# A change to a kernel

A Trainium2 kernel in Tile. Each change is traced through the code before it is run; then its result is given, and at the end why.

## The inputs

From the reference program:

~~~python
D_MODEL = 1024
BATCH = 1
SEQ = 512
DEPTH = 2
MEM_TOKENS = 256
N_BRANCH = 4
BRANCH_DIM = 512
CONV_DIM = 512
CONV_WIDTH = 3
DSA_HEADS = 8
DSA_HEAD_DIM = 64
IDX_HEADS = 8
IDX_DIM = 64
TOPK_MAX = 256
Q_BLOCK = 128
HG_HEADS = 4
HG_DK = 128
HG_DV = 128
HG_CHUNK = 64
MEM_HEADS = 4
MEM_HEAD_DIM = 128
ROPE_THETA = 500000.0
ROT_DIM = DSA_HEAD_DIM // 4
FFN_DIM = ((8 * D_MODEL // 3 + 255) // 256) * 256
EPS = 1e-6
SPLIT_SIZES = (CONV_DIM, CONV_DIM, CONV_DIM,
               DSA_HEADS * DSA_HEAD_DIM, DSA_HEAD_DIM, DSA_HEAD_DIM,
               IDX_HEADS * IDX_DIM, IDX_DIM, IDX_HEADS,
               HG_HEADS * HG_DK, HG_HEADS * HG_DK, HG_HEADS * HG_DV, HG_HEADS * HG_DV,
               MEM_HEADS * MEM_HEAD_DIM,
               N_BRANCH * D_MODEL)
IN_COLS = sum(SPLIT_SIZES)
kernel_name = 'hybrid_gated_conv_dsa_hgrn2_mem'
_drawn_inputs = setup_inputs
def setup_inputs(seed: int = 0) -> dict:
    key = jax.random.key(seed)
    ks = jax.random.split(key, 20)
    f32 = jnp.float32
    def nrm(k, shape, scale):
        return jax.random.normal(k, shape, f32) * scale
    def gain(k, shape):
        return 1.0 + 0.02 * jax.random.normal(k, shape, f32)
    return {
        'x': nrm(ks[0], (BATCH, SEQ, D_MODEL), 1.0),
        'mem': nrm(ks[1], (BATCH, MEM_TOKENS, D_MODEL), 1.0),
        'positions': jnp.broadcast_to(jnp.arange(SEQ, dtype=jnp.int32), (BATCH, SEQ)),
        'norm_mix': gain(ks[2], (DEPTH, D_MODEL)),
        'w_in': nrm(ks[3], (DEPTH, D_MODEL, IN_COLS), D_MODEL ** -0.5),
        'conv_w': nrm(ks[4], (DEPTH, CONV_WIDTH, CONV_DIM), CONV_WIDTH ** -0.5),
        'dsa_q_norm': gain(ks[5], (DEPTH, DSA_HEAD_DIM)),
        'dsa_k_norm': gain(ks[6], (DEPTH, DSA_HEAD_DIM)),
        'hgrn_lower_bounds': nrm(ks[7], (DEPTH, HG_HEADS * HG_DK), 0.5),
        'hgrn_out_norm': gain(ks[8], (DEPTH, HG_DV)),
        'mem_norm': gain(ks[9], (D_MODEL,)),
        'mem_w_kv': nrm(ks[10], (DEPTH, D_MODEL, 2 * MEM_HEADS * MEM_HEAD_DIM), D_MODEL ** -0.5),
        'mem_q_norm': gain(ks[11], (DEPTH, MEM_HEAD_DIM)),
        'mem_k_norm': gain(ks[12], (DEPTH, MEM_HEAD_DIM)),
        'w_lift': nrm(ks[13], (DEPTH, N_BRANCH, BRANCH_DIM, D_MODEL), BRANCH_DIM ** -0.5),
        'w_out': nrm(ks[14], (DEPTH, D_MODEL, D_MODEL), D_MODEL ** -0.5),
        'norm_ffn': gain(ks[15], (DEPTH, D_MODEL)),
        'ffn_w_up': nrm(ks[16], (DEPTH, D_MODEL, 2 * FFN_DIM), D_MODEL ** -0.5),
        'ffn_w_down': nrm(ks[17], (DEPTH, FFN_DIM, D_MODEL), FFN_DIM ** -0.5),
    }
def setup_inputs(seed=0):
    import zlib
    import numpy as np
    out = dict(_drawn_inputs(seed))
    spreads = {}
    factors = {'dsa_q_norm': 8.0,
     'dsa_k_norm': 8.0,
     'hgrn_lower_bounds': 4.192,
     'hgrn_out_norm': 5.98,
     'mem_norm': 8.0,
     'mem_q_norm': 8.0,
     'mem_k_norm': 8.0,
     'norm_ffn': 2.704}
    for name, (base, spread) in spreads.items():
        noise = np.random.default_rng([zlib.crc32(name.encode()), seed]).standard_normal(out[name].shape)
        drawn = base * np.exp(spread * noise) if base else spread * noise
        out[name] = __import__('jax').numpy.asarray(drawn.astype(out[name].dtype))
    for name, factor in factors.items():
        out[name] = (out[name] * factor).astype(out[name].dtype)
    return out
~~~

## The kernel

This version passes the check below. Parts that the changes do not touch are left out, as marked.

~~~python
import math
from contextlib import ExitStack
from itertools import chain
import numpy as np
import concourse.bass as bass
import concourse.tile as tile
from concourse import mybir
from concourse.masks import make_identity
from concourse._compat import with_exitstack
F32 = mybir.dt.float32
F32R = mybir.dt.float32r
I32 = mybir.dt.int32
U8 = mybir.dt.uint8
AF = mybir.ActivationFunctionType
OP = mybir.AluOpType
AX = mybir.AxisListType
PSUM = bass.MemoryType.PSUM
P = 128
S = 512
NT = S // P
D = 1024
KD = D // P
DEPTH = 2
MEM = 256
HD = 64
ROT = 16
TOPK = 128
CH = 64
NCH = S // CH
FF = 2816
EPS = 1e-6
ROPE_THETA = 500000.0
C_AX, C_AB, C_AC, C_DQ, C_DK, C_IQ, C_IK = 0, 512, 1024, 1536, 2048, 2176, 2688
C_GQ, C_GF, C_GI, C_GG, C_MQ, C_GATE = 2760, 3272, 3784, 4296, 4808, 5320
REPL = -3.0e38
NONC = -2.0e38
# ... lines 37 to 43 stand in the diff
HB = 2
HG = ["zzzHHlHHzzzHlHHHll", "zzzHHHHlzzzHHHHlll"]
WARM = 9
LOOK = ["0011", "0011"]
N_OPS = 4
W_BUFS, RAW_BUFS, G_BUFS, PT_BUFS, PR_BUFS = 3, 4, 4, 2, 6
MV_BUFS, MP_BUFS = 1, 3
PAUSE = 6
R1, R2 = 6, 3
N_COLS = 78
def pieces(value, bits, count):
    out, rest = [], value
    for _ in range(count):
        e = math.floor(math.log2(rest))
        q = 2.0 ** (e - bits + 1)
        c = math.floor(rest / q) * q
        out.append(c)
        rest -= c
    return out + [float(np.float32(rest))]
@with_exitstack
def hybrid_trunk(ctx: ExitStack, tc: tile.TileContext, x, x_t, mem, mem_t, positions, columns, w_in,
                 dsa_q_norm, dsa_k_norm, mem_w_kv, w_lift, w_out, ffn_w_up, ffn_w_down, out):
    nc = tc.nc
    act, dve, pe, pool = nc.scalar, nc.vector, nc.tensor, nc.gpsimd
    consts = ctx.enter_context(tc.tile_pool(name="consts", bufs=1))
    start = ctx.enter_context(ExitStack())
    state = ctx.enter_context(tc.tile_pool(name="state", bufs=1))
    wpool = ctx.enter_context(tc.tile_pool(name="weights", bufs=2))
    pmm = ctx.enter_context(tc.tile_pool(name="pmm", bufs=MM_BUFS, space=PSUM))
    pat = ctx.enter_context(tc.tile_pool(name="pat", bufs=2, space=PSUM))
    sp = start.enter_context(tc.tile_pool(name="start", bufs=1))
    order = mybir.DependencyInfo(mybir.DependencyClass.NoSync, mybir.DependencyReason.DATA)
    sync = mybir.DependencyInfo(mybir.DependencyClass.Sync, mybir.DependencyReason.DATA)
    tables = {AF.Exp: "natural_log_exp_and_others", AF.Ln: "natural_log_exp_and_others",
              AF.Silu: "silu_and_others"}
    table = {"set": None, "load": None, "users": []}
    def A(dst, src, func, **kw):
        name = tables.get(func)
        if name is not None and name != table["set"]:
            load = act.preload_act_table_set(name)
            for u in table["users"]:
                tc.add_manual_dep(load.ins, u.name, order, reason="table set")
            table.update(set=name, load=load.ins, users=[])
        i = act.activation(dst, src, func, **kw)
        if name is not None:
            tc.add_manual_dep(i.ins, table["load"].name, order, reason="table set")
            table["users"].append(i.ins)
        return i
    def mm_ps():
        return pmm.tile([P, 512], F32, name="mm")
    def at_ps():
        return pat.tile([P, 512], F32, name="at", bufs=AT_BUFS)
    def tr_ps():
        return pat.tile([P, 512], F32, name="tr", bufs=TR_BUFS)
    def f(ap):
        return ap.bitcast(F32)
    consts.tile([P, 256], U8, name="spacer")
    ident = consts.tile([P, P], F32, name="ident")
    make_identity(nc, ident)
    ones_d = consts.tile([P, 1], F32, name="ones_d")
    dve.memset(ones_d, 1.0 / D)
    ones_h = consts.tile([P, P], F32, name="ones_h")
    dve.memset(ones_h, 1.0 / P)
    eps = consts.tile([P, 1], F32, name="eps")
    dve.memset(eps, EPS)
    half = consts.tile([P, 1], F32, name="half")
    dve.memset(half, -math.log(2.0))
    one = consts.tile([P, 1], F32, name="one")
    dve.memset(one, 1.0)
# ... lines 113 to 126 left out
    ps = tr_ps()
    for _ in range(WARM):
# ... lines 129 to 131 left out
    memt = sp.tile([P, KD, MEM], F32, name="memt")
# ... lines 133 to 140 left out
    def g_mix(l, c):
        return col(l * KD + c)
    def g_ffn(l, c):
        return col(16 + l * KD + c)
    def g_mem(c):
        return prm[:, N_COLS - KD + c:N_COLS - KD + c + 1]
# ... lines 147 to 151 left out
        small_loads.append(nc.gpsimd.dma_start(a, bass.AP(tensor=dsa_q_norm.tensor, offset=dsa_q_norm.offset + l * HD,
                                       ap=[[0, P], [1, HD]])))
        gq_raw.append(a)
        b = consts.tile([P, HD], F32, name=f"gk{l}")
        small_loads.append(nc.gpsimd.dma_start(b, bass.AP(tensor=dsa_k_norm.tensor, offset=dsa_k_norm.offset + l * HD,
                                       ap=[[0, P], [1, HD]])))
# ... lines 158 to 177 left out
    class Chunk:
        def __init__(self, src, kt, n):
            self.kt, self.step = kt, min(kt, 1024 // n)
            self.parts = []
            for k in range(0, kt, self.step):
                e = min(kt, k + self.step)
# ... lines 184 to 186 left out
                if isinstance(src, tuple):
                    for g in range(2):
                        nc.sync.dma_start(raw.rearrange("p k (g c) -> p k g c", g=2)[:, :, g, :],
                                          src[g][k * P:e * P].rearrange("(k p) n -> p k n", p=P))
                elif len(src.shape) == 2:
                    made = [nc.sync.dma_start(raw[:, i - k:j - k], src[i * P:j * P].rearrange("(k p) n -> p k n", p=P))
                            for i, j in (((k, k + 1), (k + 1, e)) if not raw_loads else ((k, e),))]
                    loaded[0] = made[-1]
                    raw_loads.append(loaded[0])
                    at = len(raw_loads)
                    if at < 4:
                        for i in made:
                            tc.add_manual_dep(i.ins, mem_loads[at - 1].ins.name, order, reason="operands first")
                    if at < 3:
                        tc.add_manual_dep(mem_loads[at].ins, loaded[0].ins.name, order, reason="weights first")
                    if keys:
                        tc.add_manual_dep(loaded[0].ins, keys.pop().ins.name, order, reason="keys first")
                else:
                    for g in range(2):
                        nc.sync.dma_start(raw.rearrange("p k (g c) -> p k g c", g=2)[:, :, g, :], src[:, k:e, g, :])
                with tc.high_priority(offset=AHEAD):
                    if len(raw_loads) == 1:
                        dve.tensor_copy(hi[:, 1:, :], raw[:, 1:, :])
                        i = A(hi[:, :1, :], raw[:, :1, :], AF.Copy)
                    else:
                        i = A(hi, raw, AF.Copy)
                    while len(self.parts) == 1 and before_second:
                        tc.add_manual_dep(i.ins, before_second.pop().ins.name, order, reason="probabilities first")
                    while behind:
                        tc.add_manual_dep(i.ins, behind.pop().ins.name, order, reason="accumulators first")
                    i2 = dve.tensor_sub(lo, raw, f(hi))
                    raw_lows.append(i2)
                    for u, u_lo in third if len(raw_loads) == 3 else ():
                        tc.add_manual_dep(u.ins, i.ins.name, order, reason="weights first")
                        tc.add_manual_dep(u_lo.ins, i2.ins.name, order, reason="weights first")
                    while low_after:
                        tc.add_manual_dep(low_after.pop().ins, i2.ins.name, order, reason="weights first")
                    while low_behind:
                        tc.add_manual_dep(i2.ins, low_behind.pop().ins.name, order, reason="operands first")
                    while after_hi:
                        tc.add_manual_dep(after_hi.pop().ins, i.ins.name, order, reason="weights first")
                    for a in after_two:
                        tc.add_manual_dep(a.ins, i.ins.name, order, reason="weights first")
                    for a in after_los:
                        tc.add_manual_dep(a.ins, i2.ins.name, order, reason="weights first")
                self.parts.append((range(k, e), hi, lo))
            after_two.clear()
            after_los.clear()
        def at(self, k):
            hi, lo = self.parts[k // self.step][1:]
            return hi[:, k % self.step, :], lo[:, k % self.step, :]
        def tile(self, k, j):
            hi, lo = self.at(k)
            return hi[:, j * P:(j + 1) * P], lo[:, j * P:(j + 1) * P]
    def wchunk(src, kt, n):
        return Chunk(src, kt, n)
    def pair(a, k, s=slice(None)):
        return a[0][:, k, s], a[1][:, k, s]
    def features(w, a, js, k0=0, kt=None, pss=None, made=None, late_lo=False):
        kt = w.kt if kt is None else kt
        pss = [mm_ps() for _ in js] if pss is None else pss
        runs = [(part, ks) for part in range(2) for ks, _, _ in w.parts] if late_lo else [(None, ks) for ks, _, _ in w.parts]
        for part, ks in runs:
            for j, ps in zip(js, pss):
                for k in ks:
                    last = mm3(ps, w.tile(k, j), pair(a, k0 + k), k0 + k == 0, k0 + k == kt - 1, part=part)[-1]
            if made is not None and (ks[-1] == w.kt - 1 or not late_lo):
                made.append(last)
        return pss
    def tokens(w, a, t, ps, k0=0, kt=None, first=0):
# ... lines 257 to 263 stand in the diff
                made = []
                for t, ps in enumerate(pss):
                    for k in ks:
                        made += mm3(ps, pair(a, k0 + k, slice(t * P, (t + 1) * P)), w.at(k), k0 + k == 0, k0 + k == kt - 1)
# ... lines 268 to 273 stand in the diff
        bh, bl = b
        made = []
        if part != 1:
            made += [pe.matmul(ps, ah, bh, start=first, stop=False, skip_group_check=more),
                     pe.matmul(ps, ah, bl, start=False, stop=False, skip_group_check=more)]
        if part != 0:
            made += [pe.matmul(ps, al, bh, start=False, stop=last, skip_group_check=more)]
        return made
    x_dram = nc.dram_tensor("x_spill", [KD, P, S], F32, kind="Internal").ap()
    wu_dram = nc.dram_tensor("up_sums", [DEPTH, FF // 512, 4, P, 4, 512], F32, kind="Internal").ap()
    wt_dram = nc.dram_tensor("w_sums", [DEPTH, P, FF // 256, 4, 512], F32, kind="Internal").ap()
    xt_dram = nc.dram_tensor("x_tokens", [P, NT, D], F32, kind="Internal").ap()
    kv_dram = [nc.dram_tensor(f"kv{l}", [4, 2, P, 2, MEM], F32, kind="Internal").ap() for l in range(DEPTH)]
    def new_h():
        return (state.tile([P, KD, S], F32R, name="h_hi", bufs=1),
                state.tile([P, KD, S], F32R, name="h_lo", bufs=1))
    def h_chunk(h, ssq, c, gain, xs):
        A(h[0][:, c, :], xs, AF.Copy, scale=gain)
        dve.scalar_tensor_tensor(h[1][:, c, :], xs, gain, f(h[0][:, c, :]), op0=OP.mult, op1=OP.subtract)
        if ssq is None:
            return
        if c == 0:
            A(ssq, xs, AF.Square)
        else:
            sq = state.tile([P, S], F32, name="sq", bufs=2)
            A(sq, xs, AF.Square)
            dve.tensor_add(ssq, ssq, sq)
    def new_ssq():
        return state.tile([P, S], F32, name="ssq", bufs=1)
    def scratch512(n):
        return state.tile([P, S], F32, name="sq", bufs=2)[:, :n]
    def column_means(ps, ones, sq, hi, lo, scale=1.0):
        A(hi, sq, AF.Copy, scale=scale)
        dve.scalar_tensor_tensor(lo, sq, scale, f(hi), op0=OP.mult, op1=OP.subtract)
        return [pe.matmul(ps, ones, hi, start=True, stop=False), pe.matmul(ps, ones, lo, start=False, stop=True)]
    r_dram = nc.dram_tensor("r_rows", [DEPTH, S], F32, kind="Internal").ap()
    row_moves, stored, exps = [], [], []
    def first_row(tile):
        row, r_b = tile()[:, :S], state.tile([P, S], F32, name="rstd", bufs=1)
        row_moves.append(nc.gpsimd.dma_start(row, r_dram[0:1].to_broadcast([P, S])))
        tc.add_manual_dep(row_moves[1].ins, row_moves[0].ins.name, sync, reason="row first")
        row_moves.append(A(r_b.rearrange("q (t p) -> q t p", p=P), row.rearrange("q (p t) -> q t p", t=NT), AF.Copy))
        return r_b
    def norm_row(l, r_t, queue):
        out = queue.dma_start(r_dram[l].rearrange("(t p) -> p t", p=P), r_t)
        r = state.tile([P, S], F32, name="rstd", bufs=1)
        i = (queue if queue is nc.gpsimd else nc.sync).dma_start(r, r_dram[l:l + 1].to_broadcast([P, S]))
# ... lines 321 to 330 stand in the diff
    def steps(*gens):
        gens = list(gens)
        while gens:
            for g in list(gens):
                if next(g, gens) is gens:
                    gens.remove(g)
    cos2 = consts.tile([P, NT, ROT], F32, name="cos2")
    sin2 = consts.tile([P, NT, ROT], F32, name="sin2")
    pos_i = sp.tile([P, P // 4], I32, name="pos_i")[:, :NT]
    small_loads.append(nc.gpsimd.dma_start(pos_i, positions))
    late_rope = []
    def rope_tables():
        rp = sp
        pos = rp.tile([P, NT], F32, name="pos")
        dve.tensor_copy(pos, pos_i)
        r = rp.tile([P, NT, ROT // 2], F32, name="r")
        ex = np.arange(0, ROT, 2, dtype=np.float32) / np.float32(ROT)
        freq = np.float32(1.0) / np.power(np.float32(ROPE_THETA), ex, dtype=np.float32)
        freqs = rp.tile([P, ROT // 2], F32, name="freqs")
        for j in range(ROT // 2):
            pool.memset(freqs[:, j:j + 1], float(freq[j]))
        dve.tensor_mul(r, pos[:, :, None].to_broadcast([P, NT, ROT // 2]), freqs[:, None, :].to_broadcast([P, NT, ROT // 2]))
        r = r.rearrange("p a b -> p (a b)")
        def tt(name):
            return rp.tile([P, NT * ROT // 2], F32, name=name)
        def nearest(dst, src, scale):
            dve.tensor_scalar(dst, src, scale, 1.5 * 2.0 ** 23, op0=OP.mult, op1=OP.add)
            dve.tensor_scalar(dst, dst, -1.5 * 2.0 ** 23, None, op0=OP.add)
        n, q, qa, y2, sn, cs, t1 = (tt(f"rope{i}") for i in range(7))
        for period, bits, count in ((2 * math.pi * 4096, 7, 5), (math.pi / 2, 9, 3)):
            nearest(n, r, 1.0 / period)
            for c in pieces(period, bits, count):
                late_rope.append(dve.scalar_tensor_tensor(r, n, -c, r, op0=OP.mult, op1=OP.add))
        nearest(q, n, 0.25)
        dve.scalar_tensor_tensor(q, q, -4.0, n, op0=OP.mult, op1=OP.add)
        dve.scalar_tensor_tensor(qa, q, -1.0, q, op0=OP.mult, op1=OP.max)
        dve.tensor_mul(y2, r, r)
        for dst, top in ((sn, 9), (cs, 10)):
            term = lambda k: (-1.0) ** (k // 2) / math.factorial(k)
            dve.tensor_scalar(dst, y2, term(top), None, op0=OP.mult)
            for k in range(top - 2, 1, -2):
                dve.scalar_tensor_tensor(dst, dst, term(k), y2, op0=OP.add, op1=OP.mult)
        dve.scalar_tensor_tensor(sn, sn, 1.0, r, op0=OP.add, op1=OP.mult)
        dve.tensor_scalar(n, qa, -1.0, 2.0, op0=OP.mult, op1=OP.add)
        dve.tensor_mul(q, q, n)
        dve.tensor_scalar(qa, qa, -1.0, 1.0, op0=OP.mult, op1=OP.add)
        def times(dst, u, w):
            if u is cs:
                dve.scalar_tensor_tensor(dst, u, 1.0, w, op0=OP.add, op1=OP.mult)
            else:
                dve.tensor_mul(dst, u, w)
        for d, u, v, op in ((sin2, sn, cs, OP.add), (cos2, cs, sn, OP.subtract)):
            times(y2, u, qa)
            times(t1, v, q)
            y4, t4 = (x.rearrange("p (a b) -> p a b", b=ROT // 2)[:, :, None, :].to_broadcast([P, NT, 2, ROT // 2])
                      for x in (y2, t1))
            dve.tensor_tensor(d.rearrange("p a (c b) -> p a c b", c=2), y4, t4, op=op)
    h = new_h()
    mem_ss = small(2, name="mem_ss", bufs=1)
    mem_r = small(2, name="mem_r", bufs=1)
    mem_sq = sp.tile([P, D], F32, name="mem_sq")
    mt = (sp.tile([P, KD, MEM], F32R, name="mt_hi"), sp.tile([P, KD, MEM], F32R, name="mt_lo"))
    mem_r2, mem_r4 = small(4, name="mem_r2", bufs=1), small(4, name="mem_r4", bufs=1)
    def mem_operands():
        for c in range(KD):
            i = A(mt[0][:, c, :], memt[:, c, :], AF.Copy, scale=g_mem(c))
            if c < 2:
                behind.append(i)
            elif c < 4:
# ... lines 400 to 409 left out
    def mem_squares(i):
# ... lines 411 to 414 left out
        for t in range(2):
            sq = A(mem_sq, mem_in[:, t, :], AF.Square, scale=D ** -0.5, accum_out=mem_ss[:, t:t + 1])
            tc.add_manual_dep(sq.ins, i.ins.name, order, reason="operands first")
# ... lines 418 to 421 left out
    def first_h():
# ... lines 423 to 437 left out
        xc = sp.tile([P, KD, S], F32, name="xc")
        for c in range(KD):
# ... lines 440 to 444 left out
    def mem_kv(l):
        kv = sp.tile([P, 4, 2, 2, MEM], F32R, name="kv", bufs=1)
        def products(c0):
            pss = [mm_ps() for _ in range(2)]
            ws = [wchunk(mem_w_kv[l][k0 * P:(k0 + 4) * P, c0:c0 + 512], 4, 512) for k0 in (0, 4)]
            split = l == 0 and c0 == 0
            for ks, low in ((ks, low) for ks, _, _ in ws[0].parts for low in range(2 if split else 0)):
                for k in ks:
                    for t, ps in enumerate(pss):
                        (ah, al), (bh, bl) = pair(mt, k, slice(t * P, (t + 1) * P)), ws[0].at(k)
                        for a, b in ((ah, bl),) if low else ((ah, bh), (al, bh)):
                            pe.matmul(ps, a, b, start=k == 0 and a is ah and not low, stop=False)
            tokens_wide(ws, mt, KD, pss, first=2 if split else 0)
            return pss
        kus = []
        ms, r = small(8), small(8, "mk_r", 2)
        for t, ps in enumerate(products(0)):
# ... lines 462 to 479 left out
        for q in range(2):
            ps = tr_ps()
# ... lines 482 to 489 left out
        for t, ps in enumerate(products(512)):
# ... lines 491 to 504 left out
    for _ in chain(kv0, h0):
        pass
    for l in range(DEPTH):
        gq_b.append(consts.tile([P, HD], F32, name=f"gq{l}"))
        dve.tensor_scalar(gq_b[l], gq_raw[l], HD ** -0.5, None, op0=OP.mult)
    steps(mem_kv(1))
    for i in stored:
        tc.add_manual_dep(row_moves[0].ins, i.ins.name, order, reason="stores first")
    tc.add_manual_dep(late_rope[3].ins, raw_lows[14].ins.name, order, reason="weights first")
    for i, n in late_loads:
        tc.add_manual_dep(i.ins, raw_loads[n].ins.name, order, reason="weights first")
    for i in small_loads:
        tc.add_manual_dep(i.ins, raw_loads[6].ins.name, sync, reason="weights first")
# ... lines 518 to 525 left out
    def lower_bounds():
        mx, e0, e1, sm, z0 = (small(H4) for _ in range(5))
# ... lines 528 to 546 left out
    def mixer(l, h, norms, cm):
# ... lines 548 to 560 left out
        def lift(n, y, merged, last=None):
            def gates(m):
# ... lines 563 to 566 left out
                gw = wchunk(w_in[l][:, C_GATE + n * D + m * P:C_GATE + n * D + (m + 2) * P], KD, 256)
                gs = [gate_tile()[:, :S] for _ in range(2)]
                made = first_gates if n == 0 and m == 0 else None
                for g, ps in zip(gs, features(gw, h, (0, 1), made=made, late_lo=made is not None)):
# ... lines 571 to 576 left out
            for m in range(0, KD, 2):
                if look:
                    gs, ahead = ahead, gates(m + 2) if m + 2 < KD else None
# ... lines 580 to 582 left out
                pls = features(lw, y, (0, 1), pss=[at_ps(), at_ps()] if n == 2 else None)
                for i in range(2):
# ... lines 585 to 591 left out
                    if last is not None:
# ... lines 593 to 596 left out
        def run(*gens):
            gens = list(gens)
            while gens:
                for g in list(gens):
                    if next(g, gens) is gens:
                        gens.remove(g)
        def script(steps, gens):
            for c in steps:
                next(gens[c], None)
            for name, g in gens.items():
                if name != "s":
                    for _ in g:
                        pass
        def weave(main, back, ratio):
            for _ in main:
                for _ in range(ratio):
                    next(back, None)
            for _ in back:
                pass
        scaled, first_queries, mean_sq = [], [], None
        def conv_branch(y):
            for c2 in range(2):
                us = [gate_tile(), gate_tile()]
                w = wchunk(w_in[l][:, C_AX + c2 * 256:C_AX + (c2 + 1) * 256], KD, 256)
# ... lines 621 to 627 left out
                w = wchunk(w_in[l][:, C_AC + c2 * 256:C_AC + (c2 + 1) * 256], KD, 256)
                for j, ps in enumerate(features(w, h, (0, 1))):
# ... lines 630 to 634 left out
                    if l and c == 1:
                        tc.add_manual_dep(i.ins, scaled[-1].ins.name, order, reason="probabilities first")
# ... lines 637 to 641 left out
                w = wchunk(w_in[l][:, C_AB + c2 * 256:C_AB + (c2 + 1) * 256], KD, 256)
# ... lines 643 to 649 left out
        def mem_branch(mp, y_m):
            r2 = small(NT, "r2", 1)
            dve.tensor_mul(r2, r_t, r_t)
            for q in range(2):
                if q:
                    w = wchunk(w_in[l][:, C_MQ + q * 256:C_MQ + (q + 1) * 256], KD, 256)
                kvs = []
                for j in range(2):
                    k = mp.tile([P, 2, MEM], F32R, name="mk", bufs=2)
# ... lines 659 to 665 left out
                else:
                    pqs = [tr_ps() for _ in range(2)]
# ... lines 668 to 670 left out
                for j, pq in enumerate(pqs):
# ... lines 672 to 679 left out
                    if q:
                        pm = tr_ps()
# ... lines 682 to 690 left out
                for j in range(2):
                    hh, rs, k = 2 * q + j, rss[j], kvs[j]
                    v = mp.tile([P, 2, MEM], F32R, name="mv", bufs=MV_BUFS)
                    nc.sync.dma_start(f(v), kv_dram[l][hh, 1])
                    for hf in range(2):
                        ps = at_ps()
# ... lines 697 to 705 left out
                        for i in range(2):
# ... lines 707 to 710 left out
                            if len(exps) == 4:
                                tc.add_manual_dep(row_moves[2].ins, e.ins.name, order, reason="probabilities first")
                            prs.append(p)
                        dve.reciprocal(sm, sm)
                        pp = tr_ps()
# ... lines 716 to 723 left out
                        py = at_ps()[:, :2 * P]
# ... lines 725 to 731 left out
        def values(hv):
            ws = [wchunk(w_in[l][k0 * P:(k0 + 4) * P, C_GI:C_GI + 512], 4, 512) for k0 in (0, 4)]
            pss = [mm_ps() for _ in range(MM_BUFS)] + [tr_ps()]
            tokens_wide(ws, h, KD, pss)
            for t, ps in enumerate(pss):
# ... lines 737 to 740 left out
        with pool_("dsa") as dp:
# ... lines 742 to 750 left out
            def attend_steps(t, dp2, y_b):
# ... lines 752 to 754 left out
                for q in range(2):
                    probs = []
                    for i in range(4):
                        ps = at_ps()[:, :n]
# ... lines 759 to 773 left out
                    for b in range(t + 1):
                        pp = tr_ps()
# ... lines 776 to 783 left out
                pv = tr_ps()
                for q, pt in enumerate(pts):
                    c = slice(q * 2 * P, (q + 1) * 2 * P)
                    for b in range(t + 1):
                        for e in range(2):
                            i = pe.matmul(pv[e * HD:(e + 1) * HD, c], vt[:, b, :], pt[:, b, e * 2 * P:(e + 1) * 2 * P],
                                          start=b == 0, stop=b == t)
                            if q == 0 and b == 0:
                                tc.add_manual_dep(i.ins, turn.ins.name, order, reason="turns first")
                                tc.add_manual_dep(i.ins, copied[max(t - 1, 0)].ins.name, sync, reason="values together")
# ... lines 794 to 798 left out
            def attend(t, dp2, y_b):
                g = attend_steps(t, dp2, y_b)
                while True:
                    with tc.high_priority(offset=EAGER[t]):
                        done = next(g, g) is g
# ... lines 804 to 806 left out
            with pool_("idx") as ip:
# ... lines 808 to 835 left out
                def turn_heads(u, n):
                    ps = tr_ps()[:, :n * P]
# ... lines 838 to 846 left out
                        A(d[0:HD], src, AF.Copy)
                        dve.tensor_sub(d[HD:P], src, f(d[0:HD]))
                def twin_to(dst, ps, t):
                    s = slice(t * P, (t + 1) * P)
                    A(dst[0][:, s], ps, AF.Copy)
                    dve.tensor_sub(dst[1][0:HD, s], ps[0:HD], f(dst[0][0:HD, s]))
                def key_out(ps, t):
                    u = wide()
                    with tc.high_priority(offset=AHEAD):
                        A(vt[:, t, :], ps[:, HD:2 * HD], AF.Copy, scale=r_t[:, t:t + 1])
                        A(u[:, HD:2 * HD], ps[:, 0:HD], AF.Copy, scale=r_t[:, t:t + 1])
                        A(u[:, 2 * HD:4 * HD], ps[:, 2 * HD:4 * HD], AF.Copy, scale=r_t[:, t:t + 1])
                        A(u[:, 4 * HD:], ps[:, 4 * HD:], AF.Copy)
                    sq = scratch512(S)[:, :2 * P]
                    A(sq, u[:, 4 * HD:], AF.Square, scale=P ** -0.5)
                    dve.tensor_reduce(mean_sq[:, :, t], sq.rearrange("p (a b) -> p a b", b=P), axis=AX.X, op=OP.add)
                    return u
                def key_heads(u, t):
                    u = u[:, :4 * HD]
                    w = by_head(u)
                    headnorm(w[:, 1:2], 1, gk_b[l])
                    rope(w[:, 1:4], 3, t)
                    dve.tensor_copy(w[:, 0, :], w[:, 1, :])
                    ps = turn_heads(u, 2)
                    twin_to(kS, ps[:, :P], t)
                    heads_to(iqS, 0, ps[:, P:], 2, t)
                def index_out(ps, t):
                    u = wide()
                    with tc.high_priority(offset=AHEAD):
                        A(u[:, :7 * HD], ps[:, :7 * HD], AF.Copy, scale=r_t[:, t:t + 1])
                        A(iw[:, t, :], ps[:, 7 * HD:7 * HD + 8], AF.Copy, scale=r8_t[:, t:t + 1])
                    return u
                def index_heads(u, t):
                    w = by_head(u)
                    rope(w[:, :7], 7, t)
                    dve.tensor_copy(w[:, 7, :], w[:, 6, :])
                    ps = turn_heads(u, 4)
                    twin_to(ikS, ps[:, 3 * P:], t)
                    heads_to(iqS, 2, ps[:, :3 * P], 6, t)
                def query_out(ps, t):
                    u = wide()
                    with tc.high_priority(offset=AHEAD):
                        A(u, ps, AF.Copy, scale=r_t[:, t:t + 1])
                    return u
                def query_heads(u, t):
                    w = by_head(u)
                    headnorm(w, 8, gq_b[l])
                    rope(w, 8, t)
                    heads_to(qS, 0, turn_heads(u, 4), 8, t)
                def select(t):
                    n = (t + 1) * P
                    score = dp.tile([P, S], F32, name="score", bufs=1)[:, :n]
                    for hh in range(8):
                        ps = at_ps()[:, :n]
                        dots(ps, iqS, ikS, hh, t, n)
                        rel = wide()[:, :n]
                        A(rel, ps, AF.Relu, scale=HD ** -0.5)
                        if hh == 0:
                            dve.tensor_scalar(score, rel, iw[:, t, 0:1], 0.0, op0=OP.mult, op1=OP.add)
                        else:
                            dve.scalar_tensor_tensor(score, rel, iw[:, t, hh:hh + 1], score, op0=OP.mult,
                                                     op1=OP.add)
                    dve.copy_predicated(score[:, t * P:], future, neg.to_broadcast([P, P]))
                    yield
                    for i in range(TOPK // 8):
                        m8 = dp.tile([P, 16], F32, name="m8", bufs=2)[:, :8]
                        dve.max(m8, score)
                        dve.match_replace(score, m8, score, REPL)
                        if i % 4 == 3:
                            yield
# ... lines 917 to 924 stand in the diff
                        key_heads(u, t)
                    yield
                    for c0, n, evict, handle, each in ((C_DK + 256, 456, index_out, index_heads, False),
                                                       (C_DQ, 512, query_out, query_heads, True)):
                        pss = [mm_ps()[:, :n] for _ in range(MM_BUFS)] + [tr_ps()[:, :n]]
                        tokens_wide([wchunk(w_in[l][:, c0:c0 + n], KD, n)], h, KD, pss, in_turn=True)
                        us = [evict(ps, t) for t, ps in enumerate(pss)]
                        for t, u in enumerate(us):
                            if each:
                                yield
                            handle(u, t)
                        yield
                mean_sq = small(2 * NT, "mean_sq", 2).rearrange("p (j t) -> p j t", t=NT)
                y_m, y_a = new_y(), new_y()
                with pool_("memat", "left") as mp:
                    sel = chain(select(1), select(2), select(3))
                    script(EARLY[l], {"b": projections(), "c": conv_branch(y_a), "m": mem_branch(mp, y_m), "s": sel, "n": late_norm()})
                mgp = cm.enter_context(pool_("mgp", "left"))
                merged = mgp.tile([P, KD, S], F32, name="merged")
                weave(lift(3, y_m, merged), sel, R1)
            y_b = new_y()
            hvs = cm.enter_context(ExitStack())
            hv = hvs.enter_context(pool_("hv", "left")).tile([P, NT, 512], F32, name="hv")
            with pool_("att", "left") as dp2:
                first_gates, first_dots, first_probs = [], [], []
                weave(chain(values(hv), lift(0, y_a, merged)), chain(*(attend(t, dp2, y_b) for t in range(NT))), R2)
                for i in first_dots:
                    tc.add_manual_dep(i.ins, first_gates[0].ins.name, order, reason="gates first")
        with pool_("hgrn") as hp:
            y_c = new_y()
            chunk_mult = hp.tile([P, NT, P], F32, name="chunk_mult")
            dve.memset(chunk_mult, 1.0)
            dve.memset(chunk_mult[:, :, 0:1], 0.0)
            chunk_mult = chunk_mult.rearrange("p a b -> p (a b)")
            a_buf = []
            for i in range(2):
                a_i = hp.tile([P, NT, P], F32, name=f"a_intra{i}")
                dve.memset(a_i, 0.0)
                a_buf.append(a_i)
            def c3(ap):
                return ap.rearrange("p (a b) -> p a b", b=CH)
            def tmp(name, bufs=HB):
                return hp.tile([P, S], F32, name=name, bufs=bufs)
            zs = {}
            def logits():
                for q in range(2):
                    for nm, base in (("zf", C_GF), ("zq", C_GQ), ("zg", C_GG)):
                        w = wchunk(w_in[l][:, base + q * 256:base + (q + 1) * 256], KD, 256)
                        for j, ps in enumerate(features(w, h, (0, 1))):
                            z = zs[nm, 2 * q + j] = tmp(nm, 3 if nm == "zg" else 2)
                            with tc.high_priority(offset=AHEAD):
                                dve.tensor_mul(z, ps, r_b)
                        yield
            def head(hh):
                z, zq, zg = (zs[nm, hh] for nm in ("zf", "zq", "zg"))
                e, ls = tmp("e"), tmp("ls")
                A(e, z, AF.Abs)
                A(e, e, AF.Exp, scale=-1.0)
                c = slice(hh, hh + 1)
                if l == 0:
                    A(e, e, AF.Ln, bias=one[:, 0:1])
                else:
                    A(e, e, AF.Ln, scale=inv[:, c], bias=inv[:, c])
                dve.scalar_tensor_tensor(ls, z, 0.0, e, op0=OP.min, op1=OP.subtract)
                dve.tensor_sub(z, ls, z)
                if l:
                    A(e, ls, AF.Abs, bias=nllb[:, c])
                    A(e, e, AF.Exp, scale=-1.0)
                    A(e, e, AF.Ln, bias=one[:, 0:1])
                    dve.scalar_tensor_tensor(ls, ls, llb[:, c], e, op0=OP.max, op1=OP.add)
# ... lines 995 to 1027 left out
                pa = at_ps()
# ... lines 1029 to 1036 left out
                pk = tr_ps()
# ... lines 1038 to 1042 left out
                pu = tr_ps()
# ... lines 1044 to 1053 left out
                po = at_ps()
# ... lines 1055 to 1064 left out
                pm = tr_ps()
# ... lines 1066 to 1079 left out
        xT = res.tile([P, KD, S], F32, name="xT")
        for c in range(KD):
            nc.sync.dma_start(xT[:, c, :], x_dram[c] if l else x_t[c // 2, :, c % 2])
        with pool_("outp") as op:
            mg = (op.tile([P, KD, S], F32R, name="mg_hi"), op.tile([P, KD, S], F32R, name="mg_lo"))
# ... lines 1085 to 1090 left out
            residual(xT, w_out[l], mg, KD, 256, h2, ssq2, lambda c: g_ffn(l, c), op if l == DEPTH - 1 else None)
        return h2, ssq2
    last_turn = []
    def residual(xT, w2d, a, kt, cols, h2, ssq2, gain, turn=None):
        def turned(m):
            ps = tr_ps()
# ... lines 1097 to 1100 left out
        for m0 in range(0, KD, cols // P):
            w = wchunk(w2d[:, m0 * P:m0 * P + cols], kt, cols)
            pss = [mm_ps() for _ in range(cols // P)]
            for js in ([range(cols // P)] if m0 + cols // P < KD else [[j] for j in range(cols // P)]):
                features(w, a, js, 0, kt, [pss[j] for j in js])
            for j in range(cols // P):
                m = m0 + j
                dve.tensor_add(xT[:, m, :], xT[:, m, :], pss[j])
                h_chunk(h2, ssq2, m, gain(m), xT[:, m, :])
                if turn is None:
# ... lines 1111 to 1113 left out
    class Pairs:
        def __init__(self, tiles):
            self.tiles = tiles
        def __getitem__(self, at):
            _, k, s = at
            return self.tiles[k // 2][:, k % 2 * 2:k % 2 * 2 + 2, :].rearrange("p a b -> p (a b)")[:, s]
    def add_down(x_chunk, w2d, a, kt, acc, h2, ssq2, gain):
        def turned(m, xc):
            ps = tr_ps()
# ... lines 1123 to 1125 left out
        xcs = [x_chunk(m) for m in range(KD)]
        for m0 in range(0, KD, 2):
            w = wchunk(w2d[:, m0 * P:(m0 + 2) * P], kt, 256)
            xs = xcs[m0:m0 + 2]
            pss = [mm_ps() for _ in range(2)]
# ... lines 1131 to 1133 left out
            for js in ([range(2)] if m0 + 2 < KD else [[0], [1]]):
                features(w, a, js, 0, kt, [pss[j] for j in js])
# ... lines 1136 to 1138 left out
            for j, xc in enumerate(xs):
                m = m0 + j
                i = dve.tensor_add(xc, xc, pss[j])
# ... lines 1142 to 1148 left out
    def raw_tile(fp, turn=[0, None]):
        if turn[1] is not fp:
# ... lines 1151 to 1154 left out
        return wpool.tile([P, 1024], F32, name="w_raw", bufs=RAW_BUFS).rearrange("p (k n) -> p k n", n=512)
    def follow(i, earlier):
        for e in earlier:
            tc.add_manual_dep(i.ins, e.ins.name, order, reason="additions first")
    first_split, lows = [], []
    def follow_all(later, i):
        for e in later:
            tc.add_manual_dep(e.ins, i.ins.name, order, reason="weights first")
    def split(raw, earlier=()):
        n = raw.shape[1]
        hi, lo = (wpool.tile([P, 2, 512], F32R, name=nm, bufs=W_BUFS)[:, :n, :] for nm in ("w_hi", "w_lo"))
        with tc.high_priority(offset=AHEAD):
# ... lines 1167 to 1174 left out
    def weight_sums(l, gate):
        last = [gate]
        def move(dst, src, **kw):
            i = nc.gpsimd.dma_start(dst, src, **kw)
            tc.add_manual_dep(i.ins, last[0].ins.name, sync, reason="one by one")
# ... lines 1180 to 1210 left out
    def operands(fp, g0, g1, plain, n_ops):
# ... lines 1212 to 1222 left out
        highs.clear()
# ... lines 1224 to 1234 left out
    def down(fp, w2d, sums, idx, ops, evict, final, turns):
        n = len(ops)
        b0 = mm_ps()
        ba, bb, bc = [mm_ps(), mm_ps()], [b0, tr_ps()], [at_ps(), at_ps()]
# ... lines 1239 to 1253 left out
        for i in range(n):
# ... lines 1255 to 1257 left out
            if i == 0 and n == 3:
                for m in (made[0] + made[1])[PAUSE:]:
                    tc.add_manual_dep(m.ins, turns[-1].ins.name, order, reason="turns first")
            if i == 1 and n == 4:
                for t in turns[:2 * NT]:
                    tc.add_manual_dep(made[0][0].ins, t.ins.name, order, reason="turns first")
# ... lines 1264 to 1279 left out
        while plain_low and added:
            tc.add_manual_dep(plain_low.pop().ins, added[-3].ins.name, order, reason="additions first")
# ... lines 1282 to 1295 left out
        if final:
# ... lines 1297 to 1306 left out
            for q in late:
                for i in prod(bb[::-1], *q[1:4], q is late[0], *q[5:], tiles=(1,), cols=right):
# ... lines 1309 to 1317 left out
    def left_sums(fp, h):
        raw = fp.tile([P, NT, D], F32, name="acc").rearrange("p a b -> p (a b)").rearrange("p (k s) -> p k s", s=S)
        adds = [dve.tensor_add(raw[:, k:k + 2, :], f(h[0][:, k:k + 2, :]), f(h[1][:, k:k + 2, :])) for k in range(0, KD, 2)]
# ... lines 1321 to 1336 left out
    def ffn(l, h, ssq):
        mark = len(after_split)
        r_t = norm_token(ssq)
# ... lines 1340 to 1343 left out
        with tc.tile_pool(name="ffn", bufs=1, reuse_waits="tile") as fp:
# ... lines 1345 to 1356 left out
            def product(bank, o, src, first):
                for e in range(2):
# ... lines 1359 to 1361 left out
                    for t, ps in enumerate(bank):
                        for j in range(2):
# ... lines 1364 to 1366 left out
                            while t and last_turn:
                                tc.add_manual_dep(i.ins, last_turn.pop().ins.name, order, reason="turns first")
            def up_set(n, between=None, later=None):
# ... lines 1370 to 1373 left out
                b0 = mm_ps()
                ba, bb = [mm_ps(), mm_ps()], [b0, tr_ps()]
# ... lines 1376 to 1379 left out
                def copies(bank, name, bufs):
                    ts = [fp.tile([P, 512], F32, name=name, bufs=bufs) for _ in bank]
# ... lines 1382 to 1393 left out
                if between is not None:
                    between()
                bc = [at_ps(), at_ps()]
# ... lines 1397 to 1404 left out
                if later is not None:
# ... lines 1406 to 1418 left out
            def up_wide(bank):
                c = FF // 512 * 512
                w = wchunk(w_up.rearrange("(k p) (g c) -> p k g c", p=P, g=2)[:, :, :, c:c + 2 * P], KD, 512)
                us = [fp.tile([P, NT, P], F32, name="fu", bufs=4) for _ in range(2)]
                tokens_wide([w], h, KD, bank)
# ... lines 1424 to 1431 left out
            def turned(us, j, name="fx", bufs=2, ps=None, after=()):
                ps = tr_ps() if ps is None else ps
# ... lines 1434 to 1436 left out
                for e in after:
                    tc.add_manual_dep(i.ins, e.ins.name, order, reason="operands first")
                return g
            def pairs_of(us, plain, names=("fx", "fx"), spare=False):
                if names[1] == names[0] or spare:
                    return [operands(fp, *[turned(us, 2 * i + j, names[i], ps=at_ps() if spare and i and j else None,
# ... lines 1443 to 1448 left out
            def narrow_block():
                us = up_wide([at_ps(), at_ps(), tr_ps(), tr_ps()])
# ... lines 1451 to 1457 left out
            for part, idx in enumerate(((10, 0, 1), (2, 3, 4, 5), (6, 7, 8, 9))):
# ... lines 1459 to 1463 left out
                else:
# ... lines 1465 to 1470 left out
                    turns.clear()
                    ops += pairs_of(us, part == 2 and not last, ("fx", "fg"))
                final = last and part == 2
                def evict(bank, t0, cols, done=False, tail=None):
                    adds = []
                    with tc.high_priority(offset=2 * AHEAD):
                        if (t0, cols.start) not in touched:
                            touched.add((t0, cols.start))
                            for t, ps in enumerate(bank):
                                A(acc[:, t0 + t, cols], ps, AF.Copy, scale=-1.0 if cols is C2 else 1.0)
                            return adds
                        for t, ps in enumerate(bank):
                            if tail is not None and t != tail[0]:
# ... lines 1484 to 1486 left out
                            adds.append((dve.tensor_sub if cols is C2 else dve.tensor_add)(d, d, ps[:, w]))
# ... lines 1488 to 1500 left out
    for l in range(DEPTH):
        with ExitStack() as ctx_mix:
            h, ssq = mixer(l, h, (lambda: (lambda r: (r, lambda tile: norm_row(l, r, nc.scalar)))(norm_token(ssq))) if l else (lambda: norms), ctx_mix)
        h, ssq = ffn(l, h, ssq)
_INS = ['x', 'x_t', 'mem', 'mem_t', 'positions', 'columns', 'w_in', 'dsa_q_norm', 'dsa_k_norm', 'mem_w_kv', 'w_lift', 'w_out',
        'ffn_w_up', 'ffn_w_down']
def feature_major(a):
    a = np.asarray(a)[0]
    return a.T.reshape(KD // 2, 2, P, a.shape[0]).transpose(0, 2, 1, 3)
# ... lines 1510 to 1535 left out
~~~

## The check

Each version is built for the chip and then run in the instruction-level simulator with its race detector on. The run must end, and the outputs must be finite and agree with the reference within bounds. A version can fail by a data race, a semaphore race, a deadlock, NaN or inf, wrong values, a read of memory that it has not written, or a refusal by the build. The simulator fills memory that was never written with NaN and refuses most reads of bytes that still belong to an earlier tile. Tile gives a tile its slot at its first write; tiles of one tag take their slots in the order in which the code first writes them, while other ready work may be reordered; a deadlock over slots is found when the kernel is built.

## Change 1, to the kernel above

~~~diff
--- before.py
+++ after.py
@@ -37,7 +37,7 @@
 OFF = -1.0e30
 AHEAD = 3000
 EAGER = [700, 700, 0, 0]
-EARLY = ["bnmbcmmcmbmmmsccbmscmbscmbsbbss", "bnmbcmmcmbmmmsccbmscmbscmbsbbss"]
+EARLY = ["bnmbcmcmcmbmmmscbmscmbscmbsbbss", "bnmbcmcmcmbmmmscbmscmbscmbsbbss"]
 MM_BUFS = 3
 TR_BUFS = 3
 AT_BUFS = 2
@@ -257,7 +257,7 @@
         kt = w.kt if kt is None else kt
         for k in range(k0 + first, k0 + w.kt):
             mm3(ps, pair(a, k, slice(t * P, (t + 1) * P)), w.at(k - k0), k == 0, k == kt - 1)
-    def tokens_wide(ws, a, kt, pss, first=0, in_turn=False):
+    def tokens_wide(ws, a, kt, pss, first=0, in_turn=False, marks=None):
         k0, behind_part = 0, None
         for w in ws:
             for ks, _, _ in w.parts[0 if k0 else first:]:
@@ -268,6 +268,8 @@
                 for i in made if in_turn and behind_part is not None else []:
                     tc.add_manual_dep(i.ins, behind_part.ins.name, order, reason="part by part")
                 behind_part = made[-1]
+                if marks is not None:
+                    marks.append(behind_part)
             k0 += w.kt
     def mm3(ps, a, b, first, last, more=False, part=None):
         ah, al = a
@@ -321,10 +323,12 @@
         tc.add_manual_dep(i.ins, out.ins.name, sync, reason="row first")
         return r
     after_split = []
+    token_norm = []
     def norm_token(ssq):
         ps = tr_ps()
+        token_norm.clear()
         for t in range(NT):
-            pe.matmul(ps[:, t:t + 1], ssq[:, t * P:(t + 1) * P], ones_d, start=True, stop=True)
+            token_norm.append(pe.matmul(ps[:, t:t + 1], ssq[:, t * P:(t + 1) * P], ones_d, start=True, stop=True))
         r = small(NT, name="rstd_t", bufs=2)
         after_split.append(rstd_into(r, ps[:, :NT], small, NT))
         return r
@@ -917,8 +921,11 @@
                     dve.tensor_scalar(biases[t], score, REPL, OFF, op0=OP.not_equal, op1=OP.mult)
                 def projections():
                     w = wchunk((w_in[l][:, C_DK:C_DK + 256], w_in[l][:, C_MQ:C_MQ + 256]), KD, 512)
-                    pss = [mm_ps() for _ in range(MM_BUFS)] + [tr_ps()]
-                    tokens_wide([w], h, KD, pss, in_turn=True)
+                    pss = [mm_ps() for _ in range(MM_BUFS)] + [at_ps()]
+                    marks = []
+                    tokens_wide([w], h, KD, pss, in_turn=True, marks=marks)
+                    for i in token_norm if l else ():
+                        tc.add_manual_dep(i.ins, marks[1].ins.name, order, reason="products first")
                     first_queries.extend(key_out(ps, t) for t, ps in enumerate(pss))
                     yield
                     for t, u in enumerate(first_queries):
~~~

### Trace

1. Hunks in order.
 - `EARLY`: both layers' trace-order strings change.
 - `tokens_wide`: gains `marks`, appending the last matmul of each weight part.
 - `norm_token`: keeps its four matmuls in the shared list `token_norm`, cleared on each call.
 - `projections`: the fourth PSUM bank moves from tag `tr` to tag `at`. In layer 1, the four norm matmuls get a NoSync edge behind `marks[1]`.

2. The strings are counted first. The old one is `bnmbcmmcmbmmmsccbmscmbscmbsbbss`, with 8 b, 1 n, 10 m, 6 c, 6 s, 31 in all. The new one is `bnmbcmcmcmbmmmscbmscmbscmbsbbss`, with the same 8, 1, 10, 6, 6. From the second half (`bmscmbscmbsbbss`) on they agree. What moves is the second `c` (position 8 to 7) and the third `c` (15 to 9). The third `c` now comes before the index projection `b`, which moves from 10 to 11. `script` drains every generator but `s`, and `weave` drains `sel`, so nothing is lost.

3. Does `select` still find its operands? The first `s` is at position 15, after b at 1, 4 and 11. The third `next` of `projections` runs `index_out` and all four `index_heads`, since `each` is False there. So `iqS`, `ikS` and `iw` have writers traced before `select` reads them, and Tile adds those waits from the traced accesses.

4. Does the earlier second `c` read something not yet made? The line is `if l and c == 1: tc.add_manual_dep(i.ins, scaled[-1].ins.name, ...)`, in the `C_AC` loop. If one yield ends each of the three conv phases, six nexts fit, and this is the second `c`. Before it, `m` has now been stepped twice (3, 6), where it was stepped three times. The fill of `scaled` and the yields of `mem_branch` are left out. Ten `m` steps fit one yield per `q` plus one per `hf` body (2 + 8), and under that count the second step finishes the first `hf`, with the reciprocal and probabilities. The printed lines do not prove it. An empty list would stop the build, so this remains a small risk.

5. Can the earlier conv phases starve the memory branch in layer 0? `row_moves[2]`, the copy that fills `r_b`, is ordered after the fourth exp, which is now traced at the second or third `m`. If the `C_AX` evictions multiply by `r_b` (left out), two `mm` banks are held until that exp, and `C_AC` wants two more of three. The memory branch with `q == 0` takes `pqs = [tr_ps() ...]`, `ps = at_ps()`, `pp = tr_ps()` and `py = at_ps()`: no `mm` slot on printed lines. It fetches a weight chunk only `if q`. So the exp can proceed while conv waits for a bank, and then conv gets its slot. No cycle forms.

6. Bank totals: `MM_BUFS` 3, `TR_BUFS` 3 and `AT_BUFS` 2 give 8 tiles of 512 fp32, each 2 KiB, which the Trainium skill's PSUM page gives as one bank and eight per partition. `at_ps()` has the shape `[P, 512]` that `tr_ps()` has, so `ps[:, 4 * HD:]` stays in bounds. The matmul still writes PSUM and ScalarE still reads it.

7. Now the new edge. The argument order `add_manual_dep(i.ins, marks[1].ins.name)` makes the norm matmul follow the product. Chunk of n = 512: `step = min(8, 1024 // 512)` = 2, so there are four parts, `marks` has four entries and index 1 exists. `marks[1]` is the last `al`·`bh` matmul of bank t = 3 at k = 3. Parts 0 and 1 need three `mm` banks, one `at` bank, weight parts 0 and 1 (three `W_BUFS`), and `h` chunks 0 to 3.

8. Do any of these wait for `token_norm`? With the old `tr_ps()` in place there would be a cycle: the norm tile is the earlier `tr` tile, its first write would wait for `marks[1]`, and `marks[1]` needs the fourth bank, a later `tr` tile first written after it. The move to `at_ps()` takes the fourth bank out of that tag. The earlier `at` and `mm` tiles belong to the layer 0 `ffn`, and `ssq`, which the norm reads, already needs that work finished. `h` is the unscaled `xs * gain` from `h_chunk`; r is applied only after the products, as in `key_out` through `r_t`. So products need no norm.

9. Could a weight split wait on the norm? The splits use `AF.Copy`, absent from `tables`, so no table-load edge binds them. `after_two` and `after_los` point other instructions behind the splits. The fills of `behind` and `before_second`, and the uses of `after_split`, are partly unprinted; nothing printed points from rstd to part 0 or 1.

10. Is `token_norm` the right set? Layer 0's `ffn` calls `norm_token` and fills it; layer 1's mixer calls it through the `lambda`, clearing first. `key_out` uses `r_t` in the same generator step, so that call is traced before it. Four fresh instructions are then bound. For l = 0 the loop is over `()`.

11. NoSync between two PE instructions: both write PSUM on one queue into different tiles, so no data passes between them. The Trainium skill states that matmuls start and complete in program order. The `ssq` and rstd waits remain Tile's from tile accesses.

12. Values: neither sums nor operands change; per bank `k == 0` still starts and `k == 7` stops, and `at` holds one group. The four norm columns keep `start=True, stop=True`; a later start clears bits, not data, and none accumulates.

13. Weighing: the riskiest new access is the delayed norm tile of `tr`, closed by the fourth bank's `+ [at_ps()]`. The residue is `scaled[-1]` after two `m` steps and the unprinted lists. The forecast is a pass.

Verdict before the run: it passes the check (chance of passing: 79 in 100).

### Result

The version passed the check.

## Why change 1 passed

A near version deadlocked:

~~~text
DeadlockException: Deadlock detected!
Tile w_hi_9385 (needed by I-9389, InstActivation from kernel.py::87) is waiting for a slot of tag 'w_hi' (without tag= or offset=, a tile's tag is its name) of pool 'weights' (bufs=3); all of that tag's slots are held by w_hi_9364, w_hi_9371, w_hi_9378.
Tile w_raw_9804 (needed by I-9807, InstDMACopy from kernel.py::192) is waiting for a slot of tag 'w_raw' (without tag= or offset=, a tile's tag is its name) of pool 'weights' (bufs=4); all of that tag's slots are held by w_raw_9384, w_raw_9694, w_raw_9700, w_raw_9798.
[cut]
~~~

From that version to this one:

~~~diff
--- before.py
+++ after.py
@@ -922,5 +922,5 @@
                 def projections():
                     w = wchunk((w_in[l][:, C_DK:C_DK + 256], w_in[l][:, C_MQ:C_MQ + 256]), KD, 512)
-                    pss = [mm_ps() for _ in range(MM_BUFS)] + [tr_ps()]
+                    pss = [mm_ps() for _ in range(MM_BUFS)] + [at_ps()]
                     marks = []
                     tokens_wide([w], h, KD, pss, in_turn=True, marks=marks)
~~~

The riskiest place is the new edge `tc.add_manual_dep(i.ins, marks[1].ins.name, ...)`. In layer 1 it holds the norm matmuls, the first writers of the `tr_ps()` tile in `norm_token`, until the second weight part's last product. That product writes the fourth bank of `pss`.

The near version differs in one line: its fourth bank was `tr_ps()`. The deciding rule, stated with the check, is that tiles of one tag are first written in code order. The norm tile precedes that bank, as `key_out`, in the same step of `projections`, needs `r_t` and that step makes no norm call. So the bank waited for the norm, the norm for `marks[1]`, and `marks[1]` for the bank.

The printed part of the message names only the backlog, and the rest is cut. All three `w_hi` slots are held, likely by parts 0 to 2, while `w_hi_9385`, likely part 3, waits. `w_raw_9384`, likely part 3's raw tile, stays among the four `w_raw` holders, so a later load waits. With the products unable to run, the weights are never released. The `tr` tile itself is not named in the printed part, but the single differing line pins it.

Here `+ [at_ps()]` puts the fourth bank under another tag, so `marks[1]` needs nothing from the norm.

On a chip. No chip run of this version is shown, and a pass in the simulator leaves that open.

The trace in hindsight. Step 8 decided it: it derived the cycle of the old `tr_ps()` line before any message showed it, and named the tag change that removes it. The recounts hold: 31 letters in each string, 3 + 3 + 2 banks, four weight parts with `marks[1]` at k = 3.

Steps 4 and 5 rested on left-out lines: where `scaled` fills, how often `mem_branch` yields, what the `C_AX` evictions multiply by. Step 9 left some ordering lists open. The pass settles that `scaled` was not empty where `scaled[-1]` is read and that none of these places closes a cycle in this build.

To carry over. When an ordering edge delays the first write of one tile behind products into another, check that the products' tile is not a later tile of the same tag, since first writes within a tag follow code order.
